# A change to a kernel

A Trainium2 kernel in raw Bass. Each change is traced through the code before it is run; then its result is given, and at the end why.

## The inputs

From the reference program:

~~~python
D_MODEL = 1024
BATCH = 1
SEQ = 256
DEPTH = 1
CHUNK = 64
Q_BLOCK = 128
EPS = 1e-6
FOX_HEADS = 4
FOX_DIM = 128
GDN_HEADS = 4
GDN_DK = 128
GDN_DV = 128
GDN_CONV = 4
SB_HEADS = 4
SB_DIM = 128
MEM_TOKENS = 256
MEM_HEADS = 4
MEM_DIM = 128
D_FF = 2816
FFN_CONV = 3
N_BRANCH = 3
FOX_W = FOX_HEADS * FOX_DIM
GDN_KW = GDN_HEADS * GDN_DK
GDN_VW = GDN_HEADS * GDN_DV
SB_W = SB_HEADS * SB_DIM
MEM_W = MEM_HEADS * MEM_DIM
IN_SPLITS = (
    FOX_W, FOX_W, FOX_W, FOX_HEADS,
    GDN_KW, GDN_KW, GDN_VW, GDN_HEADS, GDN_HEADS, GDN_VW,
    SB_W, SB_W, SB_W,
    N_BRANCH * D_MODEL,
)
N_IN = sum(IN_SPLITS)
RET_WIDTH = D_MODEL // 2
RET_HEADS = 4
RET_HEAD_DIM = RET_WIDTH // RET_HEADS
CONV_WIDTH = D_MODEL - RET_WIDTH
CONV_GROUPS = 8
CONV_K = 3
MIX_WIDTH = RET_WIDTH + CONV_WIDTH
IN_COLS = 4 * RET_WIDTH + 3 * CONV_WIDTH
CHUNK_2 = 128
ROPE_BASE = 10000.0
N_GROUPS = 8
EXPERTS_PER_GROUP = 8
N_EXPERTS = N_GROUPS * EXPERTS_PER_GROUP
TOP_K = 2
MOE_BLOCK = 128
def setup_inputs(seed=0):
    out = dict(first_inputs(seed))
    for name, value in second_inputs(seed + 1).items():
        if name != "x":
            out[name + "_2"] = value
    return out
def setup_inputs(seed=0):
    import zlib
    import numpy as np
    out = dict(_drawn_inputs(seed))
    spreads = {}
    factors = {'fox_qnorm': 5.192,
     'fox_knorm': 7.632,
     'gdn_onorm': 3.56,
     'gate_bias': 8.0,
     'norm_xq': 8.0,
     'norm_mem': 8.0,
     'mq_norm': 8.0,
     'mk_norm': 8.0,
     'ffn_conv_b': 4.565,
     'ret_gn_w_2': 5.577,
     'norm2_w_2': 3.207,
     'router_g_b_2': 8.0,
     'router_e_b_2': 8.0,
     'final_norm_w_2': 2.845}
    for name, (base, spread) in spreads.items():
        noise = np.random.default_rng([zlib.crc32(name.encode()), seed]).standard_normal(out[name].shape)
        drawn = base * np.exp(spread * noise) if base else spread * noise
        out[name] = __import__('jax').numpy.asarray(drawn.astype(out[name].dtype))
    for name, factor in factors.items():
        out[name] = (out[name] * factor).astype(out[name].dtype)
    return out
~~~

## The kernel

This version passes the check below. Parts that the changes do not touch are left out, as marked.

~~~python
from contextlib import ExitStack
import numpy as np
import concourse.bass as bass
from concourse import mybir
ALU = mybir.AluOpType
ACT = mybir.ActivationFunctionType
F32 = mybir.dt.float32
I32 = mybir.dt.int32
BF16 = mybir.dt.bfloat16
F32R = mybir.dt.float32r
AX = mybir.AxisListType.X
P = 128
T = 256
TT = T // P
D = 1024
DC = D // P
H = 4
# ... lines 18 to 22 left out
GROUP = 4
# ... lines 24 to 26 left out
SCALE = P ** -0.5
NEG = -1e30
ROWS_W = 64 + H
SLOT = 4096
UNIT = 2048
RAW = 5
HIGH = 3
# ... lines 34 to 49 left out
UNITS = [f"{_w}{_u}" for _w in ("gq", "gk", "gv", "gz", "fq", "fk", "fv", "sq", "sk", "sv") for _u in range(2)]
# ... lines 51 to 57 left out
ORDER = {name: n for n, name in enumerate(UNITS)}
def program(nc, c1_in, c2_in, sm_in, rb_in, x_in, mem_in, dense_in, rows_w_in, router_w_in, final_w_in, experts_in, out):
    with ExitStack() as ctx:
        sems = {}
        def sem(name):
            if name not in sems:
                sems[name] = ctx.enter_context(nc.semaphore(name))
            return sems[name]
# ... lines 66 to 71 left out
        def half(v, w=T):
            return v.rearrange("p (a b) -> p a b", b=w)
# ... lines 74 to 93 left out
        B, LATE = carve("all", RINGS_END, ("c1", NC1), ("sm", NSM), ("rb", 72), ("x", DC, T), ("h", DC, T), ("h_lo", DC, T),
                        ("sq", DC, T))
        c1, sm, rb, x, h, sq = (B[k] for k in ("c1", "sm", "rb", "x", "h", "sq"))
        H_AT = LATE - 3 * DC * T
        h_high, h_low = rounded("h_high", H_AT, DC, T), rounded("h_low", H_AT + DC * T, DC, T)
        AB, _ = carve("a", LATE, ("t", 2 * H, P), ("u", 2 * H, P), ("fox_q", H, T), ("fox_k", H, T), ("fox_v", TT, 512),
# ... lines 100 to 113 left out
        M, _ = carve("m", LATE, ("mem", DC, T), ("hm_hi", DC, T), ("hm_lo", DC, T), ("q", H, T), ("k", H, T), ("v", TT, 512),
                     ("s", 2, 512), ("pt", 2, 512), ("st", 32), ("sq", H, T), ("sq_q", H, T))
        hm = rounded("hm_high", LATE + 2 * W4, DC, T), rounded("hm_low", LATE + 4 * W4, DC, T)
        ym = rounded("ym_high", LATE + 6 * W4, H, T), rounded("ym_low", LATE + 7 * W4, H, T)
        F, _ = carve("f", LATE + DC * T, ("y", 3, 2, T), ("sa", 3, T), ("act", 2, T), ("act_hi", 4, T), ("act_lo", 4, T),
# ... lines 119 to 122 left out
        R, _ = carve("r", LATE, ("cat", DC, T), ("q", H, T), ("k", H, T), ("kraw", H, T), ("v", TT, 512), ("qraw", H, T),
# ... lines 124 to 129 left out
        X, X_END = carve("x", LATE, ("lg", TT, 72), ("one_g", TT, 8), ("el", TT, E), ("r", TT, 64),
# ... lines 131 to 140 left out
        def C(name, rows=P, lo=0, n=None, base=0):
            s = C1[name]
            n = s.stop - s.start if n is None else n
            return c1[base:base + rows, s.start + lo:s.start + lo + n]
        def S_(name, i=0, base=0, rows=P):
            c = SM[name].start + i
            return sm[base:base + rows, c:c + 1]
        ident = C("ident")
        class Banks:
            def __init__(self, name, banks):
                self.banks, self.name, self.units = banks, name, {}
            def fill(self, pe, unit):
                n = len(self.units)
                self.units[unit] = n
                b, use = n % len(self.banks), n // len(self.banks)
                if use:
                    pe.wait_ge(sem(f"{self.name}_empty{b}"), use)
                return psum[:, self.banks[b], :]
            def filled(self, ins, unit):
                ins.then_inc(sem(f"{self.name}_full{self.units[unit] % len(self.banks)}"), 1)
            def full(self, unit):
                n = self.units[unit]
                return sem(f"{self.name}_full{n % len(self.banks)}"), n // len(self.banks) + 1
            def wait(self, eng, unit):
                n = self.units[unit]
                eng.wait_ge(*self.full(unit))
                return psum[:, self.banks[n % len(self.banks)], :]
            def release(self, eng, unit):
                eng.sem_inc(sem(f"{self.name}_empty{self.units[unit] % len(self.banks)}"), 1)
            def emptied(self, ins, unit):
                ins.then_inc(sem(f"{self.name}_empty{self.units[unit] % len(self.banks)}"), 1)
        proj = Banks("proj", (0, 1, 2, 3))
        aux = Banks("aux", (4, 5, 6, 7))
        GU_BANK = (6, 4)
        E_W, E_END = carve("e", 0, *((f"{nm}{b}", *shape) for b in range(2)
                                 for nm, shape in (("gu", (DC, 2, 512)), ("dn", (4, D)))))
        assert E_END == RINGS_END
        E_W["gu2"] = carve("e", X_END, ("gu2", DC, 2, 512))[0]["gu2"]
        E_W["dn2"] = carve("e", H_AT + DC * T, ("dn2", 4, D))[0]["dn2"]
        E_W["gu3_lo"] = carve("e", RINGS_END + C1_EARLY, ("gu3_lo", DC // 2, 2, 512))[0]["gu3_lo"]
        E_W["gu3_hi"] = carve("e", H_AT - DC * T, ("gu3_hi", DC // 2, 2, 512))[0]["gu3_hi"]
        E_W["dn3"] = carve("e", X_END + 2 * SLOT, ("dn3", 4, D))[0]["dn3"]
        expert_dn = [E_W[f"dn{j}"] for j in range(GROUP)]
        EARLY_GU = {0: 3, 2: 5}
# ... lines 185 to 191 left out
        LAST = len(UNITS) - 1
        def place(name):
            return (ORDER[name] - LAST - 1) % RAW
        def loaded(name):
            n = place(name)
            return sem(f"unit_loaded{n}"), 16 * (1 + len([u for u in UNITS[:ORDER[name]] if place(u) == n]))
# ... lines 198 to 211 left out
        done = {}
        block = ctx.enter_context(nc.Block())
        @block.tensor
        def _(pe):
            mm = nc.tensor.matmul
            def parts(name, kc):
                pe.wait_ge(sem("w_low"), ORDER[name] + 1)
                return [v.rearrange("p (k n) -> p k n", k=kc) for v in (high(name), low(name))]
            def product(ps, w, src, start, stop, **kw):
                mm(ps, w[0], src[0], start=start, stop=False, **kw)
                mm(ps, w[0], src[1], start=False, stop=False, **kw)
                return mm(ps, w[1], src[0], start=False, stop=stop, **kw)
            def chunk_of(pair, *at):
                return [v[(slice(None), *at)] for v in pair]
            HI = (h_high, h_low)
            def split_input(name):
                return "input_low", lambda k: quarter(name, k // 2)
            def gained_input(name):
                return "gained_low", lambda k: gained(name, k)
            def chunk_ready(ready, k, seen):
                if ready and ready[1](k) > seen[0]:
                    seen[0] = ready[1](k)
                    pe.wait_ge(sem(ready[0]), seen[0])
            def unit(name, src=HI, ready=None, order=range(DC), by_chunk=False):
                w, seen = parts(name, DC), [0]
                ps = half(proj.fill(pe, name))
                for k, i in [(k, i) for k in order for i in range(2)] if by_chunk else [(k, i) for i in range(2) for k in order]:
                    chunk_ready(ready, k, seen)
                    last = product(ps[:, i, :], chunk_of(w, k, slice(i * P, (i + 1) * P)), chunk_of(src, k, slice(None)),
                                   k == order[0] and not (by_chunk and i), k == order[-1], skip_group_check=by_chunk)
                proj.filled(last, name)
                done[name] = proj.full(name)
            def unit_tok(name, src=HI):
                w = parts(name, DC)
                ps = half(proj.fill(pe, name))
                for t in range(TT):
                    for k in range(DC):
                        last = product(ps[:, t, :], chunk_of(src, k, slice(t * P, (t + 1) * P)), chunk_of(w, k, slice(None)),
                                       k == 0, k == DC - 1)
                proj.filled(last, name)
                done[name] = proj.full(name)
            def unit_o(tile, u, src, ready):
# ... lines 254 to 265 stand in the diff
                ps = aux.fill(pe, f"ms_{name}") if first == 0 else psum[:, 4 + aux.units[f"ms_{name}"] % 4, :]
                for k in range(first, last):
                    pe.wait_ge(sem("squares"), quarter(name, k // 2))
                    ins = mm(ps[:, 0:T], C("inv1024"), sq[:, k, :], start=(k == 0), stop=(k == DC - 1))
                if last == DC:
                    aux.filled(ins, f"ms_{name}")
            def head_sums(name, ready, src, width, weights="inv128", heads=range(H), counted=0):
                for hd in heads:
                    ps = aux.fill(pe, f"{name}{hd}")
                    pe.wait_ge(sem(ready), counted + hd + 1)
                    aux.filled(mm(ps[:, 0:width], C(weights, n=P), src(hd), start=True, stop=True), f"{name}{hd}")
            pe.wait_ge(sem("consts_loaded"), 32)
            mean_square("mix")
            unit("gq0", HI, split_input("mix")); unit("gq1")
# ... lines 280 to 282 left out
            ps = aux.fill(pe, "rows")
# ... lines 284 to 310 left out
            for t in range(TT):
                for nm, src, ready in (("k", lambda hd: A["gdn_qk"][:, hd, 1, t * P:(t + 1) * P], "gdn_k"),
                                       ("v", lambda hd: A["gdn_v"][:, hd, t * P:(t + 1) * P], "gdn_v")):
                    pe.wait_ge(sem(ready), H)
# ... lines 315 to 346 left out
            def pv(name, hd, ready, pt, v):
                ps = aux.fill(pe, f"{name}{hd}")
                pe.wait_ge(sem(ready), hd + 1)
                mm(ps[:, 0:T], v[:, 0, hd * P:(hd + 1) * P], pt[:, hd % 2, 0:T], start=True, stop=False,
                   skip_group_check=True)
                aux.filled(mm(ps[:, P:T], v[:, 1, hd * P:(hd + 1) * P], pt[:, hd % 2, T:384], start=False, stop=True,
                              skip_group_check=True), f"{name}{hd}")
# ... lines 354 to 361 left out
            def sb_sums(hd):
# ... lines 363 to 368 left out
                mm(ps[:, T:384], C("tri"), lk[:, T:384], start=False, stop=True,
                   skip_group_check=True).then_inc(sem("sb_sum"), 1)
# ... lines 371 to 464 left out
            def branch(b, src, ready, steps):
# ... lines 466 to 470 left out
                for hf in range(2):
# ... lines 472 to 474 left out
                    for p in range(2):
                        o_unit(b, hf, p, src, ready)
                        step()
            branch("a", ya, "ya", [
                lambda: (state_o(0), sb_scores(0)), lambda: sb_scores(1), lambda: state_v(1), lambda: sb_sums(0),
                lambda: (sb_sums(1), state_o(1)), lambda: pv("spv", 0, "sb_a", A["pt"], A["sb_v"]),
                lambda: (pv("spv", 1, "sb_a", A["pt"], A["sb_v"]), state_v(2)), lambda: sb_scores(2)])
            sb_scores(3)
            state_o(2)
            branch("c", yc, "yc", [
                lambda: (sb_sums(2), sb_sums(3), state_v(3)),
                lambda: (pv("spv", 2, "sb_a", A["pt"], A["sb_v"]), pv("spv", 3, "sb_a", A["pt"], A["sb_v"]), state_o(3)),
                lambda: None, lambda: head_sums("oss", "gdn_osq", lambda hd: sq[:, hd, :], T)])
            branch("b", yb, "yb", [])
            unit("out00", mixed, ("mixed", lambda k: k // 2 + 1)); unit("out01", mixed)
            mean_square("mem")
            unit("out10", mixed); unit("out11", mixed)
# ... lines 492 to 506 stand in the diff
            def mem_turn(hd):
                ps = aux.fill(pe, f"mpt{hd}")
                pe.wait_ge(sem("mem_p"), hd + 1)
                for kb in range(2):
                    for t in range(TT):
                        last = nc.tensor.transpose(ps[:, kb * T + t * P:kb * T + (t + 1) * P],
                                                   M["s"][:, hd % 2, t * T + kb * P:t * T + (kb + 1) * P], ident)
                aux.filled(last, f"mpt{hd}")
            def mem_pv(hd):
                ps = aux.fill(pe, f"mpv{hd}")
                pe.wait_ge(sem("mem_pT"), hd + 1)
                for kb in range(2):
# ... lines 519 to 532 stand in the diff
                name = f"U{c}"
                w, seen = parts(name, DC), [0]
                ps = half(proj.fill(pe, f"up{c}"))
                ready = {0: gained_input("ffn"), 2: split_input("ffn")}.get(c)
                for g in range(2):
                    for k in range(DC):
                        chunk_ready(ready, k, seen)
                        last = product(ps[:, g, :], chunk_of(w, k, slice(g * P, (g + 1) * P)),
                                       chunk_of(f_gained if c < 2 else HI, k, slice(None)), k == 0, k == DC - 1)
                    if c == 0 and g == 0:
                        mean_square("ffn")
                proj.filled(last, f"up{c}")
                done[name] = proj.full(f"up{c}")
            up(0)
            up(1)
            down_ps = [half(aux.fill(pe, f"down{b}")) for b in range(4)]
            def down(j):
# ... lines 550 to 562 left out
                done[f"D{j}"] = aux.full("down3") if ends else (sem("ffn_act_used"), 2 * j + 2)
# ... lines 564 to 625 left out
            def turn_h(*ks):
                for t in range(TT):
                    for k in ks:
                        hf, i = k // 4, k % 4
# ... lines 630 to 649 left out
            done["o211"] = proj.full("o211_1")
# ... lines 651 to 656 left out
            def keep_x(*banks):
                for b in banks:
                    for t in range(TT):
                        for i in range(2):
                            o = t * T + i * P
                            last = mm(psum[:, b, o:o + P], x[:, 2 * b + i, t * P:(t + 1) * P], ident, start=(o == 0),
                                      stop=False, skip_group_check=True)
                    last.then_inc(sem("x_kept"), 1)
# ... lines 665 to 681 stand in the diff
                    if j == 3 and k == DC // 2:
                        pe.wait_ge(sem("gu_loaded3_hi"), (i + 1) * 16)
                    for s in range(4):
                        last = mm(half(psum[32 * s:32 * s + 32, GU_BANK[j % 2], 0:256], P),
                                  X["xt"][:, k, CAP * j:CAP * (j + 1)],
                                  expert_gu(j, k)[:, :, s * P:(s + 1) * P], start=(k == 0), stop=(k == DC - 1))
                last.then_inc(sem("gate_up"), 1)
            def group_pass(i):
# ... lines 690 to 700 left out
                for j in range(GROUP):
# ... lines 702 to 704 left out
                    if j == 0:
                        pe.wait_ge(sem("places"), i + 1)
                    for t in range(TT):
                        last = nc.tensor.transpose(psum[:, 7, 256 + t * P:256 + (t + 1) * P],
                                                   X["sg"][:, t, j * P:(j + 1) * P], ident)
                    last.then_inc(sem("scatter"), 1)
                    pe.wait_ge(sem("e_act"), q)
# ... lines 712 to 718 stand in the diff
                                      expert_dn[j][:, c, s * T:(s + 1) * T], start=(c == 0), stop=(c == 3))
                    last.then_inc(sem("down"), 1)
                    pe.wait_ge(sem("e_y"), q)
                    for t in range(TT):
                        for s in range(4):
                            last = mm(psum[:, s, t * T:(t + 1) * T], X["scat"][32 * s:32 * s + 32, t * P:(t + 1) * P],
                                      X["yb"][32 * s:32 * s + 32, :], start=False, stop=False, skip_group_check=True)
# ... lines 726 to 730 left out
            for b in range(4):
                last = mm(psum[:, b, 0:2], X["zero"][:, 0:P], X["zero"][:, 0:2], start=False, stop=True,
                          skip_group_check=True)
            last.then_inc(sem("moe_done"), 1)
        @block.scalar
        def _(act):
            chain = [0]
            ac = nc.scalar.activation
            def link(ins):
                chain[0] += 1
                ins.then_inc(sem("act_chain"), 1)
                act.wait_ge(sem("act_chain"), chain[0])
            warmed = [0]
            def warm(function):
                n = warmed[0]
                ac(warm_out[0:1, n:n + 1], c1[0:1, C1["eps"]], function)
# ... lines 747 to 753 stand in the diff
            def squares(name, src, ready):
                for q in range(DC // 2):
                    act.wait_ge(*ready(q))
                    ac(sq[:, 2 * q:2 * q + 2, :], src[:, 2 * q:2 * q + 2, :], ACT.Square).then_inc(sem("squares"), 1)
            def high_parts(name, src, dst):
                for q in range(DC // 2):
                    act.wait_ge(sem("normed"), chunks(name, 2 * q + 1))
                    ac(dst[:, 2 * q:2 * q + 2, :], src[:, 2 * q:2 * q + 2, :], ACT.Copy).then_inc(sem("input_high"), 1)
            def gained_high(name, src, ready, gain, dst):
                for k in range(DC):
                    if k % 2 == 0:
                        act.wait_ge(*ready(k // 2))
                    ac(dst[:, k, :], src[:, k, :], ACT.Copy, scale=S_(gain, k)).then_inc(sem("gained_high"), 1)
            w_next = [0]
            def ahead(name, n=HIGH):
                while w_next[0] <= min(ORDER[name] + n, LAST):
                    w = UNITS[w_next[0]]
                    act.wait_ge(*loaded(w))
                    if w_next[0] >= HIGH:
                        act.wait_ge(*done[UNITS[w_next[0] - HIGH]])
                    ac(high(w), raw[:, place(w), :], ACT.Copy).then_inc(sem("w_high"), 1)
                    w_next[0] += 1
# ... lines 776 to 857 left out
            def sb_evac(u):
# ... lines 859 to 866 left out
                act.sem_inc(sem("sb_qkv"), 1)
# ... lines 868 to 870 left out
            for t in range(TT):
                ps = aux.wait(act, f"turn_k{t}")
                for hd in range(H):
                    un = t * H + hd
                    ac(A["k_in"][:, un, :], ps[:, hd * P:(hd + 1) * P], ACT.Copy, scale=A["tok"][:, t, 16 + hd:17 + hd])
                    last = ac(A["k_tail"][:, un, :], ps[:, hd * P:(hd + 1) * P], ACT.Copy,
                              scale=A["tok"][:, t, 4 + hd:5 + hd])
                aux.emptied(last, f"turn_k{t}")
                ps = aux.wait(act, f"turn_v{t}")
                for hd in range(H):
                    un = t * H + hd
                    last = ac(A["v_in"][:, un, :], ps[:, hd * P:(hd + 1) * P], ACT.Copy,
                              scale=A["tok"][:, t, 8 + hd:9 + hd])
# ... lines 884 to 886 left out
            def solve_evac(lv, t):
# ... lines 888 to 890 left out
                for hd in range(H):
                    un = t * H + hd
                    last = ac(A["xx"][:, un, :], ps[:, hd * P:(hd + 1) * P], ACT.Copy,
                              scale=A["tok"][:, t, 8 + hd:9 + hd])
                link(last)
                aux.release(act, f"x{lv}{t}")
                act.sem_inc(sem("gdn_xx"), 1)
            def softmax_exp(buf, st, pre, hd, spans):
                act.wait_ge(sem(f"{pre}_max"), hd + 1)
                for t, (lo, n) in enumerate(spans):
                    last = ac(buf[:, hd % 2, lo:lo + n], buf[:, hd % 2, lo:lo + n], ACT.Exp,
                              bias=st[:, 8 * (hd % 2) + 2 + t:8 * (hd % 2) + 3 + t],
                              accum_out=st[:, 8 * (hd % 2) + 4 + t:8 * (hd % 2) + 5 + t])
                last.then_inc(sem(f"{pre}_exp"), 1)
            FSP = ((0, P), (P, T))
            def turned(name, hd, buf, n, done):
                ps = aux.wait(act, f"{name}{hd}")
                link(ac(buf[:, hd % 2, 0:n], ps[:, 0:n], ACT.Copy))
                aux.release(act, f"{name}{hd}")
                act.sem_inc(sem(done), 1)
# ... lines 911 to 929 left out
            for t in range(TT):
# ... lines 931 to 934 left out
                act.sem_inc(sem("gdn_w"), 1)
# ... lines 936 to 945 left out
            def sb_exp(hd):
                act.wait_ge(sem("sb_s"), hd + 1)
                ac(A["pt"][:, hd % 2, :], A["s"][:, hd % 2, :], ACT.Exp).then_inc(sem("sb_a"), 1)
            ng = [0]
            def gates(b, hf, p):
                if hf and not p:
                    ahead(f"o{b}_0")
                ps = half(proj.wait(act, f"g{b}{hf}{p}"))
# ... lines 954 to 962 left out
                act.sem_inc(sem("gate"), 1)
# ... lines 964 to 985 left out
            squares("mem", M["mem"], lambda q: (sem("mem_loaded"), 16))
# ... lines 987 to 995 left out
            def mem_keys(u):
                ps = proj.wait(act, f"mk{u}")
                ac(M["sq"][:, 2 * u:2 * u + 2, :], half(ps), ACT.Square)
                link(ac(M["k"][:, 2 * u:2 * u + 2, :], half(ps), ACT.Copy))
                proj.release(act, f"mk{u}")
                act.sem_inc(sem("mem_sq_k"), 2)
                ahead(f"mk{u}")
            mem_keys(0)
            warm(ACT.Sqrt)
            root("ms_xq", sq[:, 0, :])
            high_parts("xq", M["mem"], h_high)
            mem_keys(1)
            for hd in range(H):
                root(f"mss_k{hd}", M["sq"][:, hd, :])
            for u in range(2):
                ps = proj.wait(act, f"mq{u}")
                ac(M["sq_q"][:, 2 * u:2 * u + 2, :], half(ps), ACT.Square)
                link(ac(M["q"][:, 2 * u:2 * u + 2, :], half(ps), ACT.Copy))
                proj.release(act, f"mq{u}")
                act.sem_inc(sem("mem_sq_q"), 2)
                ahead(f"mq{u}")
# ... lines 1017 to 1047 stand in the diff
            gained_high("ffn", x, added(1), "norm_ffn", f_gained[0])
            squares("ffn", x, added(1))
            ahead("mo_1")
            warm(ACT.Sqrt)
            root("ms_ffn", sq[:, 0, :])
            ahead("U0")
            high_parts("ffn", M["mem"], h_high)
            ahead("U1")
            def tap(c):
# ... lines 1057 to 1065 left out
                for g in range(2):
                    ch = g * FC + c
                    last = ac(F["y"][:, c % 3, g, :], ps[:, g, :], ACT.Identity, bias=S_("ffn_b", ch),
                              scale=S_("ffn_conv", 3 * ch + 2))
# ... lines 1070 to 1084 left out
            def turn_raw(nm, u):
# ... lines 1086 to 1088 left out
                act.sem_inc(sem("raw_qk"), 1)
# ... lines 1090 to 1099 left out
            for u in range(2):
# ... lines 1101 to 1103 left out
                act.sem_inc(sem("ret_v"), 1)
                ahead(f"v2{u}")
            def ret_out(hd):
# ... lines 1107 to 1111 left out
                act.sem_inc(sem("ret_o"), 1)
            for u in range(2):
# ... lines 1114 to 1116 left out
                act.sem_inc(sem("conv_gc"), 1)
# ... lines 1118 to 1138 left out
            for u in range(2):
# ... lines 1140 to 1142 left out
                act.sem_inc(sem("conv_gb"), 1)
                ahead(f"gb2{u}")
            for u in range(2):
# ... lines 1146 to 1148 left out
                act.sem_inc(sem("ret_g"), 1)
# ... lines 1150 to 1160 left out
            ac(X["count"][:, 20:22], ps[:, 0:2], ACT.Sqrt, bias=C("eps")).then_inc(sem("n2_root"), 1)
            act.wait_ge(sem("n2_factor"), 1)
            def keep_htok(hf):
                for t in range(TT):
                    ps = proj.wait(act, f"htok{t}{hf}")
                    ac(X["htok"][:, t, hf * 512:(hf + 1) * 512], ps, ACT.Copy,
                       scale=X["count"][:, 22 + t:23 + t]).then_inc(sem("htok"), 1)
# ... lines 1168 to 1171 left out
            for t in range(TT):
                last = ac(X["r"][:, t, 8:16], X["lg"][:, t, 0:8], ACT.Exp, bias=X["r"][:, t, 1:2],
                          accum_out=X["r"][:, t, 2:3])
# ... lines 1175 to 1199 left out
            ac(tok_st[:, 2:4], tok_st[:, 0:2], ACT.Sqrt, scale=1.0 / D, bias=C("eps")).then_inc(sem("root_ready"), 1)
        @block.vector
        def _(dve):
            V = nc.vector
            chain = [0]
            def link(ins):
                chain[0] += 1
                ins.then_inc(sem("dve_chain"), 1)
                dve.wait_ge(sem("dve_chain"), chain[0])
            roots = [0]
            def inverse_root(rs):
                roots[0] += 1
                dve.wait_ge(sem("root_ready"), roots[0])
                link(V.reciprocal(rs, rs))
            def normalise(name, src, dst, gain, parts=None):
                rs = sq[:, 0, :]
# ... lines 1216 to 1243 left out
            def lows(name, n=0):
                while w_next[0] <= min(ORDER[name] + n, LAST):
                    w = UNITS[w_next[0]]
                    dve.wait_ge(sem("w_high"), w_next[0] + 1)
                    V.tensor_tensor(low(w), raw[:, place(w), :], high(w).bitcast(F32),
                                    ALU.subtract).then_inc(sem("w_low"), 1)
                    w_next[0] += 1
# ... lines 1251 to 1255 left out
            V.tensor_scalar(A["st"][:, 24:25], S_("fox_q"), SCALE, None, ALU.mult)
# ... lines 1257 to 1286 left out
            link(V.tensor_scalar(rw[64:64 + H, 4, :], rw[64:64 + H, 4, :], A["st"][64:64 + H, 30:31], -1.0, ALU.mult, ALU.mult))
            dve.sem_inc(sem("fox_c"), 1)
# ... lines 1289 to 1294 left out
            for hd in range(H):
                if hd == 2:
                    lows("fv0")
                rs = sq[:, 2 * hd:2 * hd + 2, :]
# ... lines 1299 to 1308 left out
            dve.sem_inc(sem("gdn_cols"), 1)
# ... lines 1310 to 1326 left out
            def fox_norm(nm, gain, heads):
                for hd in heads:
                    rs = sq[:, (0 if nm == "q" else H) + hd, :]
                    inverse_root(rs)
                    o = A[f"fox_{nm}"][:, hd, :]
                    V.scalar_tensor_tensor(o, o, gain, rs, ALU.mult, ALU.mult).then_inc(sem("fox_normed"), 1)
# ... lines 1333 to 1355 left out
            def solve_sub(lv, t, nm):
                ps = half(aux.wait(dve, f"{nm}{lv}{t}"), P)
                o = A[nm][:, t * H:(t + 1) * H, :]
                src = ident.rearrange("p (a b) -> p a b", a=1).broadcast_to([P, H, P]) if lv == 0 else o
                link(V.tensor_tensor(o, src, ps, ALU.subtract))
                aux.release(dve, f"{nm}{lv}{t}")
                dve.sem_inc(sem(f"gdn_{nm}"), 1)
            def softmax_max(buf, st, pre, unit, hd, spans, mask):
                n = spans[-1][0] + spans[-1][1]
                s = buf[:, hd % 2, 0:n]
                st = st[:, 8 * (hd % 2):8 * (hd % 2) + 8]
# ... lines 1367 to 1374 left out
                V.tensor_scalar(st[:, 2:4], st[:, 0:2], -1.0, None, ALU.mult).then_inc(sem(f"{pre}_max"), 1)
            def softmax_norm(buf, st, pre, hd, spans):
                st = st[:, 8 * (hd % 2):8 * (hd % 2) + 8]
# ... lines 1378 to 1383 left out
            def head_out(unit, hd, dst, done):
# ... lines 1385 to 1387 left out
                dve.sem_inc(sem(done), 1)
# ... lines 1389 to 1418 left out
            def state(n):
# ... lines 1420 to 1429 left out
                dve.sem_inc(sem("gdn_state"), 1)
            def vnew(n):
# ... lines 1432 to 1436 left out
                dve.sem_inc(sem("gdn_vnew"), 1)
            def sb_keep(hd):
# ... lines 1439 to 1441 left out
                link(V.scalar_tensor_tensor(s, ps, 0.0, A["pt"][:, hd % 2, :], ALU.max, ALU.add))
                V.tensor_tensor(s, s, C("sb_neg"), ALU.mult).then_inc(sem("sb_lk"), 1)
            def sb_masked(hd):
# ... lines 1445 to 1448 left out
                dve.sem_inc(sem("sb_s"), 1)
            ng = [0]
            def mix(b, hf, p):
# ... lines 1452 to 1468 left out
                dve.sem_inc(sem("gate_used"), 1)
# ... lines 1470 to 1477 left out
            for hd in range(H):
                if hd:
                    lows(("oc_1", "gb00", "gb01")[hd - 1])
                rs = sq[:, hd, :]
# ... lines 1482 to 1490 left out
            def residual(names, n=0):
                for nm in names:
# ... lines 1493 to 1496 left out
                    dve.sem_inc(sem("x_added"), 1)
                    n += 1
            residual(("out00", "out01"))
            lows("out11")
            normalise("mem", M["mem"], M["mem"], "norm_mem", hm)
            lows("mk0")
# ... lines 1503 to 1525 stand in the diff
                link(V.reciprocal(st[:, 6:8], st[:, 4:6]))
                o = half(M["s"][:, hd % 2, :])
# ... lines 1528 to 1538 stand in the diff
            residual(("mo2",), 2); ffn_low(2, 3)
            residual(("mo3",), 3); ffn_low(4, 5, 6, 7)
            lows("U2")
            normalise("ffn", x, M["mem"], "norm_ffn", H_PARTS)
            def scaled(c):
                ps = half(proj.wait(dve, f"up{c}"))
                link(V.tensor_tensor(F["up"][:, c, :, :], ps, sq[:, 0:1, :].broadcast_to([P, 2, T]), ALU.mult))
                proj.release(dve, f"up{c}")
                dve.sem_inc(sem("up_scaled"), 1)
# ... lines 1548 to 1550 left out
            def taps(c):
# ... lines 1552 to 1562 left out
                dve.sem_inc(sem("ffn_conv"), 1)
            def product(c):
                dve.wait_ge(sem("ffn_silu"), c + 1)
                if c >= 4:
                    dve.wait_ge(sem("ffn_act_used"), c - 3)
                link(V.tensor_tensor(F["act"][:, c % 2, :], F["sa"][:, c % 3, :], F["y"][:, c % 3, 1, :], ALU.mult))
                split(act_high[:, c % 4, :], act_low[:, c % 4, :], F["act"][:, c % 2, :]).then_inc(sem("ffn_act"), 1)
# ... lines 1570 to 1579 left out
            for b in range(4):
# ... lines 1581 to 1584 left out
                dve.sem_inc(sem("x_added"), 1)
# ... lines 1586 to 1596 left out
            def rotary(nm):
                cos, sin = (R["c2"][:, C2[f"{f}{nm}"]].rearrange("p (a b) -> p a b", a=1).broadcast_to([P, 2, T])
                            for f in ("cos", "sin"))
                for q in range(2):
# ... lines 1601 to 1606 left out
                    dve.sem_inc(sem("ret_qk"), 1)
# ... lines 1608 to 1611 left out
            def ret_decay(hd):
                ps = aux.wait(dve, f"rs{hd}")
# ... lines 1614 to 1616 left out
                link(V.tensor_tensor(R["pt"][:, hd % 2, :], ps[:, 0:384], R["c2"][:, d0:d0 + 384], ALU.mult))
                aux.release(dve, f"rs{hd}")
                dve.sem_inc(sem("ret_p"), 1)
# ... lines 1620 to 1624 left out
            def conv_in(u):
# ... lines 1626 to 1630 left out
                dve.sem_inc(sem("conv_in"), 1)
            conv_in(0)
            for hd in range(H):
# ... lines 1634 to 1637 left out
                dve.sem_inc(sem("ret_d"), 1)
# ... lines 1639 to 1650 left out
            for hd in range(H):
                if hd == 2:
                    lows("g21")
                rs = sq[:, hd, :]
# ... lines 1655 to 1670 left out
            def n2_gained(*ks):
                for k in ks:
                    V.tensor_scalar(h[:, k, :], x[:, k, :], S_("norm2", k), None, ALU.mult).then_inc(sem("n2_gained"), 1)
# ... lines 1674 to 1677 left out
            for i in range(2):
# ... lines 1679 to 1681 left out
                dve.sem_inc(sem("o211_added"), 1)
                n2_gained(6 + i)
            link(V.memset(X["zero"], 0.0))
            dve.sem_inc(sem("zeroed"), 1)
# ... lines 1686 to 1689 left out
            dve.sem_inc(sem("n2_factor"), 1)
# ... lines 1691 to 1697 left out
            dve.sem_inc(sem("group_max"), 1)
# ... lines 1699 to 1806 left out
        def _(sp):
            sp.dma_start(x, x_in).then_inc(sem("x_loaded"), 16)
            sp.dma_start(c1[:, 0:C1_EARLY], c1_in[:, 0:C1_EARLY]).then_inc(sem("consts_loaded"), 16)
            sp.dma_start(sm, sm_in).then_inc(sem("consts_loaded"), 16)
            def load_part(e, at, n, dst, landed):
                sp.dma_start(dst, experts_in[bass.ds(e, 1), :, at:at + n].rearrange("a p w -> p (a w)")
                             ).then_inc(sem(landed), 16)
            def load_gate_up(e, j):
                load_part(e, 0, 2 * SLOT, E_W[f"gu{j}"].rearrange("p c g f -> p (c g f)"), f"gu_loaded{j}")
# ... lines 1816 to 1825 left out
            def load_down(e, j):
                load_part(e, 2 * SLOT, SLOT, expert_dn[j].rearrange("p c d -> p (c d)"), f"dn_loaded{j}")
            for n, name in enumerate(UNITS):
                if n >= RAW:
                    sp.wait_ge(*done[UNITS[n - RAW]])
                if n == 3:
                    sp.dma_start(A["rows_w"], rows_w_in).then_inc(sem("rows_w_loaded"), 16)
                    sp.dma_start(c1[:, C1_EARLY:], c1_in[:, C1_EARLY:]).then_inc(sem("late_consts_loaded"), 16)
                    sp.dma_start(rb, rb_in).then_inc(sem("rb_loaded"), 16)
                if name == "mk0":
                    sp.wait_ge(sem("mixed"), 4)
                    sp.dma_start(M["mem"], mem_in).then_inc(sem("mem_loaded"), 16)
                if name == "U4":
                    sp.wait_ge(*added(0)(3))
                    sp.dma_start(R["c2"], c2_in).then_inc(sem("c2_loaded"), 16)
                    sp.dma_start(X["router_w"], router_w_in).then_inc(sem("router_w_loaded"), 16)
                if name == "U12":
                    load_down(3, 3)
                if name == "U16":
                    load_gate_up3(3, "gu3_lo")
                if name == "U20":
                    load_early(0, True)
                if n == ORDER["k21"] + RAW:
                    load_early(2, True)
# ... lines 1850 to 1864 stand in the diff
            n_iter = sp.value_load(n_iter_i[0:1, 0:1], min_val=NG, max_val=NG * MAXPASS)
            with sp.Fori(1, n_iter) as i:
                for j in range(GROUP):
                    e = sp.snap((i % NG) * GROUP + j)
                    used = i * GROUP + (j - 3)
                    sp.wait_ge(sem("gate_up"), used)
                    if j < 3:
                        load_gate_up(e, j)
# ... lines 1873 to 1875 left out
                    sp.wait_ge(sem("down"), used)
                    load_down(e, j)
            sp.wait_ge(sem("gate_up"), n_iter * GROUP)
            sp.dma_start(tok_w, final_w_in).then_inc(sem("final_w_loaded"), 16)
            for q in range(4):
                sp.wait_ge(sem("result"), q + 1)
                o = (slice(None), q // 2, slice(q % 2 * 512, (q % 2 + 1) * 512))
                sp.dma_start(out[o], tok_out[o]).then_inc(sem("stored"), 16)
            sp.wait_ge(sem("stored"), 64)
def constants():
# ... lines 1886 to 1908 left out
    for hd in range(H):
# ... lines 1910 to 1917 left out
    hf = P // 2
# ... lines 1919 to 1929 left out
    for hd in range(H):
# ... lines 1931 to 1981 left out
        for hf in range(2):
            lay_all(f"g{b}{hf}", col["gate"][:, bn * D + hf * 512:bn * D + (hf + 1) * 512], 256)
        lay_all(f"o{b}_", a[f"w_o{b}"][0], 512)
    for hf in range(2):
# ... lines 1986 to 2024 left out
~~~

## The check

Each version is built for the chip and then run in the instruction-level simulator with its race detector on. The run must end, and the outputs must be finite and agree with the reference within bounds. A version can fail by a data race, a semaphore race, a deadlock, NaN or inf, wrong values, a read of memory that it has not written, or a refusal by the build. The simulator fills memory that was never written with NaN and refuses most reads of bytes that still belong to an earlier tile.

## Change 1, to the kernel above

~~~diff
--- before.py
+++ after.py
@@ -254,12 +254,11 @@
                 name = f"{tile}_{u // 2}"
                 w, seen = parts(name, H), [0]
                 ps = half(proj.fill(pe, f"{tile}{u}"))
-                for i in range(2):
+                for k, i in [(k, i) for k in range(H) for i in range(2)]:
                     n = 2 * (u % 2) + i
-                    for k in range(H):
-                        chunk_ready((ready, lambda k: k + 1) if u == 0 else None, k, seen)
-                        last = product(ps[:, i, :], chunk_of(w, k, slice(n * P, (n + 1) * P)), chunk_of(src, k, slice(None)),
-                                       k == 0, k == H - 1)
+                    chunk_ready((ready, lambda k: k + 1) if u == 0 else None, k, seen)
+                    last = product(ps[:, i, :], chunk_of(w, k, slice(n * P, (n + 1) * P)), chunk_of(src, k, slice(None)),
+                                   k == 0 and i == 0, k == H - 1, skip_group_check=True)
                 proj.filled(last, f"{tile}{u}")
                 done[name] = proj.full(f"{tile}{u}")
             def mean_square(name, first=0, last=DC):
@@ -492,15 +491,19 @@
             unit("mk0", hm, split_input("mem"))
             mean_square("xq")
             unit("mk1", hm)
-            unit("mq0", HI, split_input("xq"))
+            unit("mq0", HI, split_input("xq"), by_chunk=True)
             head_sums("mss_k", "mem_sq_k", lambda hd: M["sq"][:, hd, :], T)
             unit("mq1")
-            head_sums("mss_q", "mem_sq_q", lambda hd: M["sq_q"][:, hd, :], T, heads=(0, 1))
-            unit_tok("mv0", hm)
-            head_sums("mss_q", "mem_sq_q", lambda hd: M["sq_q"][:, hd, :], T, heads=(2, 3))
+            def query_sums(u):
+                ps = aux.fill(pe, f"mss_q{u}")
+                pe.wait_ge(sem("mem_sq_q"), 2 * (u + 1))
+                for n in range(2 * TT):
+                    hd, t = 2 * u + n // TT, n % TT
+                    last = mm(ps[:, n:n + 1], M["sq_q"][:, hd, t * P:(t + 1) * P], C("inv128", n=1), start=True, stop=True)
+                aux.filled(last, f"mss_q{u}")
             def mem_scores(hd):
                 ps = half(aux.fill(pe, f"mS{hd}"))
-                pe.wait_ge(sem("mem_qk"), H + hd + 1)
+                pe.wait_ge(sem("mem_kn"), hd + 1)
                 for t in range(TT):
                     last = mm(ps[:, t, :], M["q"][:, hd, t * P:(t + 1) * P], M["k"][:, hd, :], start=True, stop=True)
                 aux.filled(last, f"mS{hd}")
@@ -519,14 +522,17 @@
                     last = mm(ps[:, 0:T], M["v"][:, kb, hd * P:(hd + 1) * P], M["pt"][:, hd % 2, kb * T:(kb + 1) * T],
                               start=(kb == 0), stop=(kb == 1))
                 aux.filled(last, f"mpv{hd}")
+            query_sums(0)
             mem_scores(0)
             mem_scores(1)
+            query_sums(1)
+            unit_tok("mv0", hm)
+            mem_turn(0); mem_turn(1)
+            mem_scores(2); mem_scores(3)
+            mem_pv(0); mem_pv(1)
             unit_tok("mv1", hm)
-            for hd in range(H):
-                mem_turn(hd)
-                if hd + 2 < H:
-                    mem_scores(hd + 2)
-                mem_pv(hd)
+            mem_turn(2); mem_turn(3)
+            mem_pv(2); mem_pv(3)
             for u in range(4):
                 unit_o("mo", u, ym, "ym")
             def up(c):
@@ -665,17 +671,20 @@
             pe.wait_ge(sem("htok"), 4)
             keep_x(0, 1, 2, 3)
             pe.wait_ge(sem("member"), 1)
+            while len(aux.units) % 4 != 2:
+                skipped = f"not_for_ranks{len(aux.units)}"
+                aux.fill(pe, skipped)
+                aux.release(pe, skipped)
             ps = aux.fill(pe, "rank")
             mm(ps[:, 0:E], C("before"), X["member"][:, 0, :], start=True, stop=True)
             mm(ps[:, E:2 * E], C("ones", n=P), X["member"][:, 0, :], start=True, stop=False)
             aux.filled(mm(ps[:, E:2 * E], C("before"), X["member"][:, 1, :], start=False, stop=True), "rank")
-            aux.fill(pe, "gate_up_bank")
             ps = aux.fill(pe, "count")
             mm(ps[:, 0:E], C("ones", n=P), X["member"][:, 0, :], start=True, stop=False)
             aux.filled(mm(ps[:, 0:E], C("ones", n=P), X["member"][:, 1, :], start=False, stop=True), "count")
             pe.wait_ge(sem("zeroed"), 1)
             def gate_up(i, j):
-                pe.wait_ge(sem(f"gu_loaded{j}"), (i + (2 if j in EARLY_GU else 1)) * 16)
+                pe.wait_ge(sem(f"gu_loaded{j}"), (i + {0: 2, 1: 4, 2: 2, 3: 1}[j]) * 16)
                 for k in range(DC):
                     if j == 0 and k == DC // 2:
                         pe.wait_ge(sem("xt_hi_kept"), i + 1)
@@ -712,7 +721,7 @@
                     nc.tensor.transpose(psum[:, GU_BANK[j % 2], 256:384], X["act"], ident).then_inc(sem("e_turned"), 1)
                     pe.wait_ge(sem("e_actT"), q)
                     pe.wait_ge(sem("scatter_kept"), q)
-                    pe.wait_ge(sem(f"dn_loaded{j}"), (i + 1) * 16)
+                    pe.wait_ge(sem(f"dn_loaded{j}"), (i + {0: 1, 1: 2, 2: 2, 3: 1}[j]) * 16)
                     for c in range(4):
                         for s in range(4):
                             last = mm(psum[32 * s:32 * s + 32, 7, 0:256], X["actT"][:, CAP * c:CAP * (c + 1)],
@@ -747,7 +756,7 @@
                 warmed[0] += 1
             def root(unit, out, n=T, scale=1.0):
                 ps = aux.wait(act, unit)[:, 0:n]
-                ps = ps if n == T else half(ps)
+                ps = half(ps) if n > T else ps
                 link(ac(out, ps, ACT.Sqrt, scale=scale, bias=C("eps")))
                 aux.release(act, unit)
                 act.sem_inc(sem("root_ready"), 1)
@@ -1017,31 +1026,33 @@
             def mem_values(u):
                 ps = half(proj.wait(act, f"mv{u}"))
                 proj.emptied(ac(M["v"][:, :, u * 256:(u + 1) * 256], ps, ACT.Copy), f"mv{u}")
-            warm(ACT.Sqrt)
-            for hd in (0, 1):
-                root(f"mss_q{hd}", M["sq_q"][:, hd, :])
-            mem_values(0)
-            for hd in (2, 3):
-                root(f"mss_q{hd}", M["sq_q"][:, hd, :])
-            ahead("mv0")
+            rq = M["st"][:, 16:16 + TT * H]
+            for u in range(2):
+                root(f"mss_q{u}", rq[:, 2 * TT * u:2 * TT * (u + 1)], 2 * TT)
             def mem_exp(hd):
                 ps = half(aux.wait(act, f"mS{hd}"))
                 st = M["st"][:, 8 * (hd % 2):8 * (hd % 2) + 8]
                 act.wait_ge(sem("mem_max"), hd + 1)
                 for t in range(TT):
+                    n = TT * hd + t
                     last = ac(M["s"][:, hd % 2, t * T:(t + 1) * T], ps[:, t, :], ACT.Exp, bias=st[:, 2 + t:3 + t],
-                              accum_out=st[:, 4 + t:5 + t])
+                              scale=rq[:, n:n + 1], accum_out=st[:, 4 + t:5 + t])
                 link(last)
                 aux.release(act, f"mS{hd}")
                 act.sem_inc(sem("mem_exp"), 1)
             warm(ACT.Exp)
             mem_exp(0)
             mem_exp(1)
+            ahead("mq1")
+            mem_values(0)
+            ahead("mv0")
+            turned("mpt", 0, M["pt"], 512, "mem_pT")
+            turned("mpt", 1, M["pt"], 512, "mem_pT")
+            mem_exp(2)
+            mem_exp(3)
             mem_values(1)
-            for hd in range(H):
-                turned("mpt", hd, M["pt"], 512, "mem_pT")
-                if hd + 2 < H:
-                    mem_exp(hd + 2)
+            turned("mpt", 2, M["pt"], 512, "mem_pT")
+            turned("mpt", 3, M["pt"], 512, "mem_pT")
             ahead("mv1")
             act.wait_ge(sem("normed"), chunks("xq"))
             ahead("mo_0")
@@ -1503,23 +1514,21 @@
             residual(("out10", "out11"), 2)
             lows("mq0")
             normalise("xq", x, M["mem"], "norm_xq", H_PARTS)
-            lows("mv0")
-            V.tensor_scalar(M["st"][:, 24:25], S_("mq"), SCALE, None, ALU.mult)
-            def mem_norm(nm, gain, heads):
+            lows("mq1")
+            link(V.scalar_tensor_tensor(M["st"][:, 24:25], S_("mk"), SCALE, S_("mq"), ALU.mult, ALU.mult))
+            rq = M["st"][:, 16:16 + TT * H]
+            def mem_norm(heads):
                 for hd in heads:
-                    rs = M["sq" if nm == "k" else "sq_q"][:, hd, :]
+                    rs = M["sq"][:, hd, :]
                     inverse_root(rs)
-                    o = M[nm][:, hd, :]
-                    V.scalar_tensor_tensor(o, o, gain, rs, ALU.mult, ALU.mult).then_inc(sem("mem_qk"), 1)
-            mem_norm("k", S_("mk"), range(H))
-            lows("mv1")
-            mem_norm("q", M["st"][:, 24:25], (0, 1))
-            lows("mo_0")
+                    o = M["k"][:, hd, :]
+                    V.scalar_tensor_tensor(o, o, M["st"][:, 24:25], rs, ALU.mult, ALU.mult).then_inc(sem("mem_kn"), 1)
             def mem_max(hd):
                 ps = half(aux.wait(dve, f"mS{hd}"))
                 st = M["st"][:, 8 * (hd % 2):8 * (hd % 2) + 8]
                 link(V.tensor_reduce(st[:, 0:2], ps, AX, ALU.max))
-                V.tensor_scalar(st[:, 2:4], st[:, 0:2], -1.0, None, ALU.mult).then_inc(sem("mem_max"), 1)
+                V.scalar_tensor_tensor(st[:, 2:4], st[:, 0:2], -1.0, rq[:, TT * hd:TT * hd + TT], ALU.mult,
+                                       ALU.mult).then_inc(sem("mem_max"), 1)
             def mem_norm_p(hd):
                 st = M["st"][:, 8 * (hd % 2):8 * (hd % 2) + 8]
                 dve.wait_ge(sem("mem_exp"), hd + 1)
@@ -1528,11 +1537,20 @@
                 V.tensor_tensor(o, o, st[:, 6:8].rearrange("p (a b) -> p a b", b=1).broadcast_to([P, TT, T]),
                                 ALU.mult).then_inc(sem("mem_p"), 1)
             mout = lambda hd: head_out("mpv", hd, ym, "ym")
-            mem_max(0)
-            mem_norm("q", M["st"][:, 24:25], (2,))
-            mem_max(1); mem_norm_p(0); mem_norm_p(1)
-            mem_norm("q", M["st"][:, 24:25], (3,))
-            mem_max(2); mout(0); mem_norm_p(2); mem_max(3); mout(1); lows("mo_1"); mem_norm_p(3); mout(2); mout(3)
+            mem_norm((0, 1))
+            lows("mv0")
+            mem_norm((2, 3))
+            inverse_root(rq[:, 0:2 * TT])
+            mem_max(0); mem_max(1)
+            inverse_root(rq[:, 2 * TT:4 * TT])
+            mem_norm_p(0); mem_norm_p(1)
+            lows("mv1")
+            mem_max(2); mem_max(3)
+            lows("mo_0")
+            mout(0); mout(1)
+            mem_norm_p(2); mem_norm_p(3)
+            lows("mo_1")
+            mout(2); mout(3)
             lows("U0")
             residual(("mo0",))
             residual(("mo1",), 1); ffn_low(0, 1)
@@ -1850,15 +1868,29 @@
                 sp.dma_start(raw[:, place(name), :], dense_in[n]).then_inc(loaded(name)[0], 16)
             sp.wait_ge(sem("ret_p"), H)
             load_early(0, False)
+            def load_slot(u):
+                raw_at, high_at = UNIT * place(u) - SLOT, UNIT * (ORDER[u] % HIGH)
+                assert 0 <= raw_at <= 2 * SLOT - 2 * UNIT
+                g = E_W["gu1"].rearrange("p c g f -> p (c g f)")
+                load_part(1, raw_at, UNIT, g[:, raw_at:raw_at + UNIT], "gu_loaded1")
+                if high_at == 0:
+                    load_part(1, 3 * UNIT, UNIT, g[:, 3 * UNIT:], "gu_loaded1")
+                else:
+                    load_down_half(1, high_at // UNIT - 1)
+            def load_down_half(e, hf):
+                load_part(e, 2 * SLOT + hf * UNIT, UNIT, expert_dn[e][:, 2 * hf:2 * hf + 2, :].rearrange("p c d -> p (c d)"),
+                          f"dn_loaded{e}")
+            sp.wait_ge(*done["g21"])
+            load_down_half(2, 0)
             sp.wait_ge(sem("cat"), 2 * H)
             load_early(2, False)
-            sp.wait_ge(*done[UNITS[LAST - RAW + 2]])
+            sp.wait_ge(*done["o200"])
             load_down(0, 0)
-            sp.wait_ge(*done[UNITS[LAST]])
-            load_gate_up(1, 1)
-            load_down(1, 1)
+            for u in ("o201", "o210", "o211"):
+                sp.wait_ge(*done[u])
+                load_slot(u)
             sp.wait_ge(*aux.full("ms_n2"))
-            load_down(2, 2)
+            load_down_half(2, 1)
             sp.wait_ge(sem("x_kept"), 4)
             load_gate_up3(3, "gu3_hi")
             sp.wait_ge(sem("n_iter"), 1)
~~~

### Trace

1. Hunks in diff order.
- `unit_o`: loop becomes chunk-outer; start only at `k == 0 and i == 0`; proj banks 0-3.
- PE memory phase: `mq0` by chunk; `query_sums` (two aux fills replacing four); `mem_scores` waits `mem_kn`; new order of mv0, turns, scores, pv.
- PE ranks: padding fills until `len(aux.units) % 4 == 2`; `gate_up_bank` gone; wait counts for `gu_loaded{j}` and `dn_loaded{j}`.
- ACT: `root` accepts narrow n; `rq = M["st"][:, 16:24]`; `mem_exp` takes `scale=rq`; reordering.
- DVE: k carries both gains; q stays raw; `mem_max` multiplies by `rq`; reordering.
- SP: expert 1 and dn2 loaded in pieces behind individual units.

2. `unit_o`. Both 256-column halves fill one 2 KiB bank. At (k,i)=(0,0) the first of three matmuls has start and clears the bank's bits. At (0,1) start is False: bits clear, so it overwrites, which is the idiom the Trainium skill's PSUM page allows for disjoint columns of one bank. At k=1..3 both halves add, and both stop at k=3. `chunk_ready` raises `ym` to 1,2,3,4 on i=0, so i=1 is covered. `mq0` uses the same form, already in `unit`.

3. `query_sums` values. u=1, n=3: hd=3, t=1, column 3, then `rq` column 4+3=7, and `mem_exp` reads `TT*hd+t`=7. For u=0, n=0 it is column 0. Output [128,1] = 128 tokens, lhsT [128,128], rhs one `inv128` column; each start/stop pair clears bits only, data stays. `root` with n=4 takes `ps` plain since 4 > 256 is false; n=256 stays plain and n=512 still goes through `half`.

4. Algebra. Column 24 is `mk*SCALE*mq`, linked; k is multiplied by that and its own root. The logit is rq·(q·k'), and rq>0, so the row maximum scales by rq: bias is −max·rq. `activation` gives exp(scale·in+bias). All operands are fp32 [128,1] or [128,2], legal on ACT and DVE.

5. Does PE read raw `M["q"]` before it exists? `query_sums(0)` waits `mem_sq_q` ≥ 2, incremented after the linked Copy of heads 0,1; `query_sums(1)` waits 4 before `mem_scores(2)`. ScalarE is FIFO, so the Square before each Copy is finished too. Closed.

6. Root order. ACT: ms_xq, mss_k0..3, mss_q0, mss_q1. DVE `inverse_root`: normalise, k0,k1,k2,k3, rq[0:4], rq[4:8]. They match, provided the hidden normalise body takes one root as before.

7. Aux slots, from mss_k0 as n: k0-3 at n..n+3, mss_q0 n+4, mS0, mS1, mss_q1 n+7, mpt0 n+8 (needs mss_q0), mpt1 (mS0), mS2 (mS1), mS3 (mss_q1), mpv0 (mpt0), mpv1 (mpt1), mpt2 (mS2), mpt3 (mS3), mpv2 (mpv0), mpv3 (mpv1). ACT releases mss_q0, mss_q1, mS0, mS1, then mpt0, mpt1, mS2, mS3, then mpt2, mpt3. Every need is met by an earlier step; mpv0 and mpv1 are released by `mout(0); mout(1)`, ahead of `mem_norm_p(2)`. mss_q1 needs PE past mS1, hence `mem_kn` ≥ 2, which DVE gives first in `mem_norm((0, 1))`. No cycle.

8. Weights. `lows("mv0")` needs the high of mv0, made in `ahead("mk1")` (mk1+3 in the PE's order) before the roots. `lows("mv1")` needs `ahead("mq0")`, `lows("mo_0")` needs `ahead("mq1")`; both run in the printed mq loop, so the later `ahead("mq1")` does nothing. `lows("mo_1")` needs `ahead("mv0")`, which waits for mv0, already awaited by `mem_values(0)`. The unit order itself is left out; the PE order implies it.

9. Reuse of buffers. `mem_max(2)` rewrites st[0:4] after `mem_norm_p(0)` waited `mem_exp` ≥ 1. `mem_exp(2)` rewrites `M["s"]` slot 0 after `turned("mpt", 0...)` saw the transposes finish. `turned(2)` rewrites pt slot 0: mpt2 full comes after `mem_pv(0)` on PE, and MATMULs complete in program order. `mem_pv(2)` reads v head 2: `mem_values(1)` precedes `turned(2)` on FIFO ACT.

10. Aliases. hm sits at LATE+2·W4 = LATE+2048, so W4=1024 and `ym_high` at LATE+6144 is exactly `M["q"]`, `ym_low` exactly `M["k"]`. Does `mout(0)` overwrite live q? It waits for mpv0, which PE issues after `mem_scores(3)`. hm, read by the later mv1, is free until the mo units, which follow mv1 on PE.

11. Expert 1. Base R0: gu1 begins at 12288, raw slot p at 12288+2048p−4096, so the raw ring is taken as 8192..18432 and high as 18432..24576, which equals two experts of 12288 = `RINGS_END`. Places for o201, o210, o211 are 2,3,4: raw_at 0, 2048, 4096, inside the assert. Three consecutive ORDER values give high slots 0,1,2 once each: gu1's last quarter and both halves of dn1. Counts: gu1 four DMAs, so (i+4)·16; dn1 two, dn2 two, dn0 and dn3 one. Each wait asks for the complete sum, so shared semaphores are safe. `done[u]` implies ACT, DVE and PE are finished with that unit's raw and high. `done["o200"]` is the old `UNITS[LAST-3]`. Whether `done` holds o201 and o210 is in left-out lines, though PE must issue those units.

12. dn2. At H_AT+2048 its first half is h_low, its second `sq`. The second half still waits for `ms_n2`. The first now waits only for g21. LAST−3..LAST are the o2 units, and the weight order makes g21 the last unit before them, so h_low's product readers are finished. A hidden store of cat's low part there would race; the lines are left out, but cat's conv half must be written while g2 still reads h_low, which speaks against it.

13. Ranks. Two fewer mss_q fills would shift the banks; padding fixes rank on bank 6, count on 7. A skipped fill waits for the previous release before PE increments `empty`, so no wait meets a foreign increment. Bank 6 is then gate_up's j=0 bank: could `gate_up` overwrite rank before DVE reads it? xt is gathered from places derived from rank, and scatter's bank 7 writes follow `pe.wait_ge(sem("places"), i + 1)`. The order follows the data; the gather's own lines are left out.

14. Weighing: no printed line yields a fault. The riskiest access is the early dn2 half over h_low, closed by `sp.wait_ge(*done["g21"])`; the bank 6 rank is next, resting on the places chain. Passing is the likeliest result, with a data race the main remaining risk.

Verdict before the run: it passes the check (chance of passing: 77 in 100).

### Result

The version deadlocked.

~~~text
DeadlockException: Deadlock detected!
simulate(): machine quiescent with 57 timeline(s) still parked — deadlock:
  core 0 I-10368: parked on SemWait { wait: SyncWait { sync_type: semaphore, id: 192, ant_name: Some("n_iter"), wait_mode: sem_ge_imm, wait_value: Some(1), wait_reg: None }, receive_overhead_ns: 0 }
  core 0 I-10480: parked on SemWait { wait: SyncWait { sync_type: semaphore, id: 96, ant_name: Some("barrier_Pool_Activation_PE_DVE_SP_gather"), wait_mode: sem_ge_imm, wait_value: Some(4), wait_reg: None }, receive_overhead_ns: 8 }
  core 0 I-6216: parked on SemWait { wait: SyncWait { sync_type: semaphore, id: 174, ant_name: Some("xt_hi_kept"), wait_mode: sem_ge_imm, wait_value: Some(1), wait_reg: None }, receive_overhead_ns: 29 }
[cut]
~~~

## Trying a fix

The message parks one wait on `n_iter` at 1 and one on `xt_hi_kept` at 1, which is `gate_up(0, 0)` on PE at `k == DC // 2`. So PE is past the rank and count matmuls, and their consumers stopped. `full` derives its target from the unit's number, `n // 4 + 1`, but the new padding loop numbers a unit with `fill` and only calls `release`; `full` gets no increment. The loop likely starts at remainder 3: four `mss_q` fills became two, and the old rank likely stood at 1. It then skips slots 3, 0 and 1. Rank in slot 2 arrives, while count in slot 3 awaits one increment more than PE posts. Each skipped unit must supply that increment. Step 13 checked only the `empty` side. The old `gate_up_bank` likewise lacked one, apparently with no later wait on its bank.

~~~diff
--- before.py
+++ after.py
@@ -675,4 +675,5 @@
                 skipped = f"not_for_ranks{len(aux.units)}"
                 aux.fill(pe, skipped)
+                pe.sem_inc(aux.full(skipped)[0], 1)
                 aux.release(pe, skipped)
             ps = aux.fill(pe, "rank")
~~~

Each skipped unit now raises both semaphores of its bank, so count's target is reached by its own matmul. The added increment follows the fill's wait for the previous release, hence comes after the increments that earlier waits counted, including SP's wait for `ms_n2`; no semaphore race should arise. Banks 6 and 7 stay as chosen. Remaining risk: the expert loop beyond this point has not run yet, and bank 6's rank reader is left out. Chance of passing: 86 in 100.

The patched version passed the check.

The run ends without the deadlock, and no race on either semaphore of a skipped bank is reported; it was not run on a chip. The patch cures the fault and gives up no printed part of the change. Remainder 3 was a guess at left-out lines, which no run prints. That count's wait is the one that fell short is inferred from it: the message is cut, its printed part names no wait on a bank, and the lines that wait for rank and count are left out. That the shortfall was on a `full` semaphore is borne out, since the patch adds that increment alone.

## Why change 1 failed

The rule that decides comes from the code: a wait for at least a count never passes if fewer increments are posted than its target, and `full` takes that target from the number `fill` gives out. A chip would hang too (not run); the Trainium skill's page "Debugging Trainium Hangs" lists unsatisfiable semaphore waits as a cause.

Before the change, the one printed bare fill stood between rank and count, so neither shared its bank.

The trace in hindsight. Step 13 went wrong. It says "A skipped fill waits for the previous release before PE increments `empty`, so no wait meets a foreign increment" and stops there. That looks only for surplus increments. It assumed without checking that the full side stays in step.

`full` is printed, and its target uses the same `units` dictionary that the padding enlarges. The padding contains no `filled`. Setting one skipped use beside the next unit on that bank would have shown the shortfall.

Step 14 repeats the omission: it ranks a data race as the main remaining risk and names no hang. Its "no printed line yields a fault" is false, since the padding loop and `full` are both printed. The trace named no second fault. The early load over `h_low` in step 12 stands in the patched version and ran clean there.

To carry over. When a change adds placeholder uses to a ring of banks whose wait targets come from the use number, count both semaphores, full and empty, for the next real use of each skipped bank.
